# A change to a kernel

A Trainium2 kernel in raw Bass. Each change is traced through the code before it is run; then its result is given, and at the end why.

## The inputs

From the reference program:

~~~python
D_MODEL = 1024
BATCH = 1
SEQ = 128
DEPTH = 2
DEC_BATCH = 1
DEC_SEQ = 512
PAST_LEN = 128
GRID_W = 64
D_MIX = D_MODEL
D_ATTN = D_MIX // 2
D_CONV = D_MIX - D_ATTN
N_HEADS = 4
HEAD_DIM = D_ATTN // (2 * N_HEADS)
V_DIM = 2 * HEAD_DIM
CONV_W = 3
D_FF = 2816
ROPE_BASE = 10000.0
EPS = 1e-6
Q_BLOCK = 128
N_MOD = 6
D_IN = 3 * D_ATTN + 3 * D_CONV
SPLITS = (D_ATTN, 2 * D_ATTN, 3 * D_ATTN, 3 * D_ATTN + D_CONV, 3 * D_ATTN + 2 * D_CONV)
kernel_name = 'hybrid_diffattn_shortconv_dit_step'
_drawn_inputs = setup_inputs
def setup_inputs(seed: int = 0) -> dict:
    key = jax.random.key(seed)
    ks = jax.random.split(key, 24)
    f32 = jnp.float32
    nrm = lambda k, shape, s: jax.random.normal(k, shape, f32) * s
    return {
        'x_prompt': nrm(ks[0], (BATCH, SEQ, D_MODEL), 1.0),
        'x_sample': nrm(ks[1], (DEC_BATCH, DEC_SEQ, D_MODEL), 1.0),
        'cache_k': nrm(ks[2], (DEC_BATCH, DEPTH, PAST_LEN, N_HEADS, 2, HEAD_DIM), 1.0),
        'cache_v': nrm(ks[3], (DEC_BATCH, DEPTH, PAST_LEN, N_HEADS, V_DIM), 1.0),
        'c': nrm(ks[4], (DEC_BATCH, D_MODEL), 1.0),
        'c_ctx': nrm(ks[5], (D_MODEL,), 1.0),
        'w_mod': nrm(ks[6], (DEPTH, D_MODEL, N_MOD * D_MODEL), D_MODEL ** -0.5),
        'b_mod': nrm(ks[7], (DEPTH, N_MOD * D_MODEL), 0.02),
        'norm1_g': 1.0 + nrm(ks[8], (DEPTH, D_MODEL), 0.02),
        'w_in': nrm(ks[9], (DEPTH, D_MODEL, D_IN), D_MODEL ** -0.5),
        'q_norm_g': 1.0 + nrm(ks[10], (DEPTH, HEAD_DIM), 0.02),
        'k_norm_g': 1.0 + nrm(ks[11], (DEPTH, HEAD_DIM), 0.02),
        'lambda_q1': nrm(ks[12], (DEPTH, HEAD_DIM), 0.1),
        'lambda_k1': nrm(ks[13], (DEPTH, HEAD_DIM), 0.1),
        'lambda_q2': nrm(ks[14], (DEPTH, HEAD_DIM), 0.1),
        'lambda_k2': nrm(ks[15], (DEPTH, HEAD_DIM), 0.1),
        'subln_g': 1.0 + nrm(ks[16], (DEPTH, V_DIM), 0.02),
        'conv_w': nrm(ks[17], (DEPTH, CONV_W, D_CONV), CONV_W ** -0.5),
        'conv_norm_g': 1.0 + nrm(ks[18], (DEPTH, D_CONV), 0.02),
        'w_out': nrm(ks[19], (DEPTH, D_MIX, D_MODEL), D_MIX ** -0.5),
        'norm2_g': 1.0 + nrm(ks[20], (DEPTH, D_MODEL), 0.02),
        'w_up': nrm(ks[21], (DEPTH, D_MODEL, 2 * D_FF), D_MODEL ** -0.5),
        'ffn_conv_w': nrm(ks[22], (DEPTH, CONV_W, 2 * D_FF), CONV_W ** -0.5),
        'w_down': nrm(ks[23], (DEPTH, D_FF, D_MODEL), D_FF ** -0.5),
    }
def setup_inputs(seed=0):
    import zlib
    import numpy as np
    out = dict(_drawn_inputs(seed))
    spreads = {}
    factors = {'norm1_g': 2.932,
     'q_norm_g': 8.0,
     'lambda_q1': 3.171,
     'lambda_q2': 4.166,
     'lambda_k2': 5.615,
     'subln_g': 6.35,
     'conv_norm_g': 5.401,
     'norm2_g': 3.163}
    for name, (base, spread) in spreads.items():
        noise = np.random.default_rng([zlib.crc32(name.encode()), seed]).standard_normal(out[name].shape)
        drawn = base * np.exp(spread * noise) if base else spread * noise
        out[name] = __import__('jax').numpy.asarray(drawn.astype(out[name].dtype))
    for name, factor in factors.items():
        out[name] = (out[name] * factor).astype(out[name].dtype)
    return out
~~~

## The kernel

This version passes the check below. Parts that the changes do not touch are left out, as marked.

~~~python
import math
from contextlib import ExitStack
import concourse.bass as bass
import numpy as np
from concourse import mybir
F32 = mybir.dt.float32
F32R = mybir.dt.float32r
ALU = mybir.AluOpType
ACT = mybir.ActivationFunctionType
AX = mybir.AxisListType
ds = bass.ds
P = 128
# ... lines 13 to 15 left out
SEQ, DEC, PAST = 128, 512, 128
# ... lines 17 to 23 left out
SCALE = HD ** -0.5
T = 644
HALF = T // 2
C_PROMPT, C_SAMPLE = 1, 130
TOK_TILES = [C_PROMPT] + [C_SAMPLE + P * i for i in range(DEC // P)]
NT = len(TOK_TILES)
SEQS = [(C_PROMPT, SEQ, 0), (C_SAMPLE, DEC, 1)]
PIECES = [(C_PROMPT, SEQ, 0, C_PROMPT, 0), (C_SAMPLE, HALF - C_SAMPLE, 0, C_SAMPLE, 1),
# ... lines 32 to 38 stand in the diff
UC = 256
SLOT = KT * UC
CHUNKS = [12, 10]
CH0 = [0, 12]
Q_U, C_U, O_U = 0, 6, 12
UP_U = [16, 36]
DN_U = [28, 46]
N_SPLIT = 54
# ... lines 47 to 56 left out
def load_order():
    mod = [("mod", j) for j in range(MOD_LAYER)]
    split = [("split", n) for n in range(UP_U[0] + 2)]
# ... lines 60 to 67 left out
def raw_of(n):
    return ORDER.index(("split", n)) if n < UP_U[0] + 2 else n + MOD_LAYER - (2 if n < DN_U[0] + 2 else 0)
# ... lines 70 to 82 left out
def hybrid_step(nc, x_prompt, x_sample, cache_k, cache_v, c_sample, c_ctx, w_mod, b_mod, norm1_g, w_in, q_norm_g,
# ... lines 84 to 86 left out
    with ctx:
# ... lines 88 to 98 left out
        rms5 = sb("rms5", [P, NT])
        ssq = sb("ssq", [P, T])
        sq = sb("sq", [P, T])
        diag = sq
        tmp = sb("tmp", [P, 2, T])
        ident = sb("ident", [P, P])
        ones = sb("ones", [P, P])
# ... lines 106 to 111 left out
        gain = sb("gain", [P, KT, 2])
# ... lines 113 to 150 left out
        g_hi = sb("g_hi", [P, CHUNKS[0] * T], F32R, scope=mlp)
        g_lo = sb("g_lo", [P, CHUNKS[0] * T], F32R, scope=mlp)
# ... lines 153 to 162 left out
        ps = ctx.enter_context(nc.psum_tensor("ps", [P, 8, 512], F32))
# ... lines 164 to 174 left out
        row_read, modT_full, mod_ready = sem("row_read"), sem("modT_full"), sem("mod_ready")
# ... lines 176 to 200 left out
        up_read, taps_ready, silu_ready, gm_ready, gh_ready, g_ready = (
            sem(s) for s in ("up_read", "taps_ready", "silu_ready", "gm_ready", "gh_ready", "g_ready"))
# ... lines 203 to 219 left out
        def _(sp):
# ... lines 221 to 232 left out
            with sp.Fori(0, DEPTH) as l:
# ... lines 234 to 258 left out
                for r in range(2, len(ORDER)):
# ... lines 260 to 265 left out
                    elif n < UP_U[0]:
                        split_unit(n)
                    else:
                        up_unit(n % 2, n - UP_U[0])
# ... lines 270 to 272 left out
                free_of_split(UP_U[0] + 1)
                up_unit(1, 3)
                with sp.Fori(0, CHUNKS[0] // 2 - 2) as i:
                    for b in range(2):
                        sp.wait_ge(split_full[b], l * SPLIT_SLOT + ((UP_U[0] + 2) // 2 + 2) + i)
                        up_unit(b, 2 * i + (4 + b))
                for c in range(2):
                    if c == 1:
                        with sp.Fori(0, CHUNKS[1] // 2) as i:
                            for b in range(2):
                                sp.wait_ge(split_full[b], l * SPLIT_SLOT + (UP_U[1] // 2 + 1) + i)
                                up_unit(b, 2 * i + (CH0[1] + b))
                    if c == 0:
                        for i in range(2):
                            for b in range(2):
                                free_of_mod(MOD_LAYER - 1 + b) if i else free_of_split(DN_U[0] - 2 + b)
                                apart(sp)
                                load(b, w_down_v, l * (FF // P), CHUNKS[0], (2 * i + b) * P, P)
# ... lines 291 to 294 left out
                    with sp.Fori(0 if c else 2, 4) as i:
                        for b in range(2):
                            sp.wait_ge(split_full[b], l * SPLIT_SLOT + (DN_U[c] // 2 + 1) + i)
                            load(b, w_down_v, l * (FF // P) + CH0[c], CHUNKS[c], (2 * i + b) * P, P)
# ... lines 299 to 327 left out
        def _(pe):
            mm = nc.tensor.matmul
            def gemm(out, b, kt, width, col, mov_hi, mov_lo, first=True, last=True):
                wh = w_hi[:, b, 0:kt * width].rearrange("p (t n) -> p t n", n=width)
                wl = w_lo[:, b, 0:kt * width].rearrange("p (t n) -> p t n", n=width)
                for k in range(kt):
                    mm(out, wh[:, k, col:col + P], mov_hi(k), start=first and k == 0, stop=False)
                    mm(out, wh[:, k, col:col + P], mov_lo(k), start=False, stop=False)
                    ins = mm(out, wl[:, k, col:col + P], mov_hi(k), start=False, stop=last and k == kt - 1)
                return ins
            def mod_sum(l, h, u, b, landed_at):
                pe.wait_ge(raw_full[b], landed_at)
                if u == 0:
                    if l is not None:
                        pe.wait_ge(mod_ready, MOD_LAYER_G * l + h + MOD_PRE_G)
                    elif h:
                        pe.wait_ge(mod_ready, h)
                wu = raw[:, b, :].rearrange("p (t n) -> p t n", n=UC)
                for part in range(2):
                    for q in range(4):
                        k = 4 * part + q
                        ins = mm(ps[QUAD * q:QUAD * (q + 1), 7, u * UC:(u + 1) * UC], cT[:, k, :], wu[:, k, :],
                                 start=part == 0, stop=part == 1)
                ins.then_inc(mod_used, 1)
            def mod_turn(l, h):
                if l is None:
                    pe.wait_ge(row_read, h + 1)
                else:
                    pe.wait_ge(row_read, MOD_LAYER_G * l + h + (MOD_PRE_G + 1))
                    apart(pe)
                for t in range(4):
                    ins = mm(ps[:, 7, 2 * t:2 * t + 2], mod_row[:, t * P:(t + 1) * P], sel[:, :],
                             start=True, stop=True)
                ins.then_inc(modT_full, 1)
            def stat(l, which):
                pe.wait_ge(ssq_ready, 3 * l + (1 + which))
                for last, part in enumerate((ssq, sq)):
                    if last and which != 1:
# ... lines 366 to 379 stand in the diff
            pe.sem_inc(unit_done[0], 1)
            pe.sem_inc(unit_done[1], 1)
            def pre_sum(h):
                for u in range(2):
                    mod_sum(None, h, u, u, 32 * (h + 1))
            def x_sample(ks):
                for k in ks:
                    bank = (2 + k) % 5
# ... lines 388 to 405 left out
            mod_turn(None, 0)
# ... lines 407 to 412 left out
            mm(ps[:, 4, :], ones[0:1, :], brow[0:1, 0:512], start=True, stop=True).then_inc(setup_full, 1)
            mm(ps[:, 5, 0:256], ones[0:1, :], brow[0:1, 512:768], start=True, stop=True).then_inc(setup_full, 1)
# ... lines 415 to 417 left out
            mod_turn(None, 1)
# ... lines 419 to 421 left out
            mod_turn(None, 2)
            pre_sum(3)
            mod_turn(None, 3)
            with pe.Fori(0, DEPTH) as l:
                stat(l, 0)
                spread(l, 0)
                def qkv_unit(b, t, c0, signal, follow=False):
                    col = TOK_TILES[t]
                    wh = w_hi[:, b, :].rearrange("p (t n) -> p t n", n=UC)
                    wl = w_lo[:, b, :].rearrange("p (t n) -> p t n", n=UC)
                    out = ps[:, t, c0:c0 + UC]
                    for k in range(KT):
                        if follow:
                            pe.wait_ge(h_ready, (NORM1 + NORM2) * l + (t * KT + k + 1))
                        mm(out, h_hi[:, k, col:col + P], wh[:, k, :], start=k == 0, stop=False)
                        mm(out, h_hi[:, k, col:col + P], wl[:, k, :], start=False, stop=False)
                        ins = mm(out, h_lo[:, k, col:col + P], wh[:, k, :], start=False, stop=k == KT - 1)
                    if t == NT - 1:
                        ins.then_inc(unit_done[b], 1)
                    elif signal:
                        ins.then_inc(qkv_full, 1)
                def pair_steps(h, b, t):
                    u = t // 2
                    if t == 0:
                        mod_turn(l, h - 1)
                    elif t % 2:
                        slot = b if u == 0 else 1 - b
                        r2 = mod_raw(4 + 2 * b + u) // 2
# ... lines 450 to 456 stand in the diff
                    if (b, t) == (1, 0):
                        mod_sum(l, 0, 0, 0, landed(l, mod_raw(0)))
                    elif (b, t) == (1, 1):
                        mod_sum(l, 0, 1, 1, landed(l, mod_raw(1)))
                    elif (b, t) == (0, 2):
                        mod_turn(l, 0)
                    elif (b, t) == (0, 3):
                        mod_sum(l, 1, 0, 0, landed(l, mod_raw(2)))
                    elif (b, t) == (0, 4):
# ... lines 466 to 503 left out
                def qk_scores(i):
# ... lines 505 to 509 left out
                    for s in range(2):
# ... lines 511 to 514 left out
                        for j, (a, e) in enumerate(parts):
                            if s and j:
                                pe.wait_ge(bank3_first, (ROUNDS - NH) * l + (hd * (NT - 1) + t))
                            ins = mm(scores[:, s * N_KEY + a:s * N_KEY + e],
# ... lines 519 to 533 left out
                def pv(i):
# ... lines 535 to 540 left out
                    for j, kt in enumerate(tiles):
                        ins = mm(ps[:, 7, 0:VD], aT[:, j * P:(j + 1) * P], v[:, kt, hd * VD:(hd + 1) * VD],
# ... lines 543 to 545 left out
                for i in range(HALVES):
                    conv_half(i)
                    if i == 0:
                        mod_turn(l, 5)
# ... lines 550 to 563 left out
                def out_unit(n, b):
                    def chain(j, h, k0=0, k1=KT):
# ... lines 566 to 568 left out
                        for k in range(k0, k1):
                            if n == 0 and j == 0 and k >= 4:
                                pe.wait_ge(mix_ready, MIXN * l + (4 * h + k - 3))
                            hh, hl = (part[:, k, h * HALF:(h + 1) * HALF] for part in (h_hi, h_lo))
                            mm(out, wh[:, k, :], hh, start=k == 0, stop=False)
                            mm(out, wh[:, k, :], hl, start=False, stop=False)
                            ins = mm(out, wl[:, k, :], hh, start=False, stop=k == KT - 1)
# ... lines 576 to 594 left out
                    else:
                        for j in range(2):
                            pe.wait_ge(x_ready, 16 * l + (2 * n + j + 7))
                            chain(j, 0)
                            if j == 0:
                                mod_turn(l, n + 5)
# ... lines 601 to 609 left out
                mod_turn(l, 9)
                stat(l, 2)
                def up_half(b, h, follow=False):
                    w = [[half[:, b, s * KT * P:(s + 1) * KT * P].rearrange("p (t n) -> p t n", n=P)
                          for s in range(2)] for half in (w_hi, w_lo)]
                    for k in range(KT):
                        if follow:
                            pe.wait_ge(h_ready, (NORM1 + NORM2) * l + (NORM1 + KT * h + k + 1))
                        hh, hl = (part[:, k, h * HALF:(h + 1) * HALF] for part in (h_hi, h_lo))
                        for s in range(2):
                            out = ps[:, 4 * b + 2 * s + h, 0:HALF]
                            mm(out, w[0][s][:, k, :], hh, start=k == 0, stop=False)
                            mm(out, w[0][s][:, k, :], hl, start=False, stop=False)
                            ins = mm(out, w[1][s][:, k, :], hh, start=False, stop=k == KT - 1)
                    if h:
                        ins.then_inc(unit_done[b], 1)
                def up_pair_sum(h, u):
                    r = mod_raw(2 * h + u)
                    mod_sum(l, h, u, r % 2, landed(l, r))
                up_pair_sum(10, 0)
                up_pair_sum(10, 1)
                spread(l, 2)
                pe.wait_ge(split_full[0], usable(l, UP_U[0]))
# ... lines 633 to 648 stand in the diff
                    with pe.Fori(1 - c, CHUNKS[c] // 2) as i:
                        for b in range(2):
                            pe.wait_ge(split_full[b], l * SPLIT_SLOT + (UP_U[c] // 2 + 2) + i)
                            pe.wait_ge(up_read, 22 * l + 2 * i + (CH0[c] + b + 1))
                            if c and b:
                                pe.wait_ge(dn_read, 8 * l + (2 + 8))
                                apart(pe)
                            for h in range(2):
                                up_half(b, h)
                    def down(b, h, k0, k1):
                        kf = CHUNKS[c]
                        wh, wl = (half[:, b, 0:kf * P].rearrange("p (t n) -> p t n", n=P) for half in (w_hi, w_lo))
                        out = ps[:, 4 * b + h, 0:HALF]
                        for k in range(k0, k1):
                            gh, gl = (g[:, k * T + h * HALF:k * T + (h + 1) * HALF] for g in (g_hi, g_lo))
                            mm(out, wh[:, k, :], gh, start=k == 0, stop=False)
                            mm(out, wh[:, k, :], gl, start=False, stop=False)
                            ins = mm(out, wl[:, k, :], gh, start=False, stop=k == kf - 1)
# ... lines 667 to 670 left out
                            pe.wait_ge(dn_read, at(8 * l + (b + 1), i, 2))
                        else:
                            pe.wait_ge(x_ready, at(16 * l + (b + 15), i, 2))
                    last = CHUNKS[c] - 2
                    pe.wait_ge(g_ready, 22 * l + (CH0[c] + last))
                    for b in range(2):
                        pe.wait_ge(split_full[b], usable(l, DN_U[c] + b))
                        bank_read(b, None)
# ... lines 679 to 693 stand in the diff
                            bank_read(b, i)
                            for h in range(2):
                                down(b, h, 0, CHUNKS[c])
            for j in range(2 * NT):
                kh, t = divmod(j, NT)
                if j in YT_WAITS:
                    pe.wait_ge(x_ready, 16 * DEPTH + YT_WAITS[j])
                if j >= 8:
                    pe.wait_ge(yT_read, j - 7)
                for s in range(4):
                    ins = nc.tensor.transpose(ps[:, YT_BANKS[j], s * P:(s + 1) * P],
                                              x[:, 4 * kh + s, TOK_TILES[t]:TOK_TILES[t] + P], ident[:, :])
                ins.then_inc(yT_full, 1)
        @block.scalar
        def _(act):
            A = nc.scalar.activation
            def rows(l, h):
                act.wait_ge(mod_used, 2 * h + 2 if l is None else MOD_LAYER * l + (MOD_PRE + 2 * h + 2))
                A(mod_row[:, :], ps[:, 7, :], ACT.Copy).then_inc(row_read, 1)
# ... lines 713 to 737 left out
            rows(None, 0)
            act.wait_ge(lam_ready, 1)
            A(lam_s[:, :], lam_s[:, :], ACT.Exp).then_inc(lam_exp, 1)
            rows(None, 1)
            for k in range(KT):
                if k in (3, 5):
                    rows(None, 2 + k // 5)
# ... lines 745 to 747 left out
                elif k:
# ... lines 749 to 756 left out
            with act.Fori(0, DEPTH) as l:
                def split_hi(n, i=None, size=SLOT):
                    split_hi_of(l, n, i, size)
                def rms(which, scale):
                    act.wait_ge(sum_ready, 3 * l + (1 + which))
                    A(rms5[:, :], rms5[:, :], ACT.Sqrt, bias=eps[:, :], scale=scale).then_inc(rms_ready, 1)
                def norm_hi(base, k, dst_src, vec):
                    act.wait_ge(tmp_ready, NORMED * l + (base + k + 1))
                    for dst, src, s in dst_src:
# ... lines 766 to 779 stand in the diff
                        dst = kT[:, :, K_PAST:K_PAST + P]
                    elif n <= NT:
                        dst = qT[:, :, (n - 1) * P:n * P]
                    else:
                        t = n - 1 - NT
                        c0 = K_PROMPT if t == 0 else K_SAMPLE + (t - 1) * P
                        dst = kT[:, :, c0:c0 + P]
                    act.wait_ge(qkT_full, 11 * l + (n + 1))
# ... lines 788 to 804 left out
                for p in range(3):
                    for t in range(NT):
                        if t == NT - 1 and p:
                            rows(l, 2 * p)
                        if p:
                            qk_copy(1 + (p - 1) * NT + t)
                    split_hi(2 * p + 2)
                    if p == 0:
                        rows(l, 1)
# ... lines 814 to 819 stand in the diff
                        if t < NT - 1:
                            act.wait_ge(qkv_full, 12 * l + (4 * p + t + 1))
# ... lines 822 to 828 stand in the diff
                        split_hi(C_U + unit + 1)
                    if unit % 3 == 0:
                        if i == 12:
                            act.wait_ge(xb_read, 16 * l + 8)
                        if i % 4 == 3:
                            act.wait_ge(unit_done[unit % 2], done(l, C_U + unit))
                        else:
                            act.wait_ge(conv_full, 18 * l + (3 * unit + i % 4 + 1))
# ... lines 837 to 862 left out
                for t in range(NT):
                    c0 = TOK_TILES[t]
                    act.wait_ge(oT_full, NT * l + (t + 1))
                    A(h_hi[:, 0:4, c0:c0 + P], ps[:, OT_BANKS[t], :].rearrange("p (s n) -> p s n", n=P), ACT.Copy,
# ... lines 867 to 869 left out
                split_hi(C_U + 7)
                for h in range(2):
                    for k in range(4):
                        act.wait_ge(tmp_ready, NORMED * l + (NORM1 + 4 * h + k + 1))
                        for c0, n, hf, p0, s in PIECES:
                            if hf == h:
                                ins = A(h_hi[:, 4 + k, c0:c0 + n], tmp_h[:, k, p0:p0 + n], ACT.Copy)
# ... lines 877 to 882 left out
                for n in range(4):
                    square(2 * n)
                    rows(l, 6 + n)
                    square(2 * n + 1)
                    if n < 3:
                        split_hi(O_U + n + 2)
                rms(2, 1.0 / D)
                rows(l, 10)
                for h in range(2):
                    for k in range(KT):
# ... lines 893 to 899 stand in the diff
                    act.wait_ge(unit_done[b], at(done(l, n), i))
                    both = ps[:, 4 * b:4 * b + 4, 0:HALF]
                    A(ub[:, :, :].rearrange("p s (h n) -> p (s h) n", h=2), both, ACT.Copy)
                    for s in range(2):
                        w = V_FFN + V_FT + s * (V_FT // 2) + gate
                        ins = A(cen[:, s, :].rearrange("p (h n) -> p h n", h=2), both[:, 2 * s:2 * s + 2, :],
                                ACT.Copy, scale=vl[:, w:w + 1] if i is None else vl[:, ds(i * 2 + w, 1)])
                    ins.then_inc(up_read, 1)
                    split_hi(n + 2, i, nxt_size)
                    act.wait_ge(taps_ready, at(22 * l + (gate + 1), i, 2))
                    A(cen[:, 0, :], cen[:, 0, :], ACT.Silu).then_inc(silu_ready, 1)
                    act.wait_ge(gm_ready, at(22 * l + (gate + 1), i, 2))
                    A(g_hi[:, j * T:(j + 1) * T] if i is None else g_hi[:, ds(i * (2 * T) + j * T, T)],
                      gt[:, :], ACT.Copy).then_inc(gh_ready, 1)
                for c in range(2):
                    pairs = CHUNKS[c] // 2
                    with act.Fori(0, pairs - 1) as i:
                        for b in range(2):
# ... lines 918 to 923 stand in the diff
                                square(KT + b, i)
# ... lines 925 to 932 stand in the diff
                            if b == 0:
                                split_hi_of(l + 1, 0)
                        else:
                            split_hi(DN_U[c] + 6 + b + 2)
            for j in range(2 * NT):
                act.wait_ge(yT_full, j + 1)
                kh, t = divmod(j, NT)
                A(xin[:, t, kh * 512:(kh + 1) * 512], ps[:, YT_BANKS[j], :], ACT.Copy).then_inc(yT_read, 1)
        @block.vector
        def _(dve):
            V = nc.vector
            def mod_post(l, h):
                dve.wait_ge(modT_full, h + 1 if l is None else MOD_LAYER_G * l + (MOD_PRE_G + h + 1))
                if l is not None:
                    apart(dve)
                vec = h // 2 if l is None else (h // 2 + 2) % NMOD
                c0 = vec * KT + 4 * (h % 2)
                if l is None:
                    bias = vecs[:, 0, V_BMOD + c0:V_BMOD + c0 + 4]
                elif h < 8:
                    bias = vl[:, V_BMOD + c0:V_BMOD + c0 + 4]
                else:
                    bias = vecs[:, :, :].rearrange("p l n -> p (l n)")[
                        :, ds(((DEPTH - 1) - l) * V_N + (V_BMOD + c0), 4)]
                V.tensor_tensor(modv[:, vec, 4 * (h % 2):4 * (h % 2) + 4, :],
                                ps[:, 7, 0:8].rearrange("p (t s) -> p t s", s=2),
                                bias.unsqueeze(2).broadcast_to([P, 4, 2]), ALU.add).then_inc(mod_ready, 1)
# ... lines 960 to 964 left out
            V.memset(ones[:, :], 1.0)
# ... lines 966 to 970 left out
            dve.sem_inc(up_read, 2)
# ... lines 972 to 997 left out
            for l in range(DEPTH):
                V.tensor_scalar(vecs[:, l, V_SUB:V_SUB + 1], vecs[:, l, V_SUB:V_SUB + 1], 1.0 - LAM_INIT[l], None,
                                ALU.mult)
            lv = lamb[:, :, :, :].rearrange("p (a c) l n -> p a c (l n)", c=2)
            V.tensor_tensor(lamp[:, :, :, :].rearrange("p a l n -> p a (l n)"), lv[:, :, 0, :], lv[:, :, 1, :],
                            ALU.mult)
# ... lines 1004 to 1011 left out
            mod_post(None, 0)
# ... lines 1013 to 1024 left out
            mod_post(None, 1)
# ... lines 1026 to 1028 left out
            mod_post(None, 2)
            x_squares(range(3, 5))
            mod_post(None, 3)
# ... lines 1032 to 1035 left out
                V.tensor_tensor(w_lo[:, b, 0:size], raw[:, b, 0:size], w_hi[:, b, 0:size].bitcast(F32),
                                ALU.subtract).then_inc(split_full[b], 1)
            split_lo_of(0, 0)
            with dve.Fori(0, DEPTH) as l:
                def split_lo(n, i=None, size=SLOT):
                    split_lo_of(l, n, i, size)
                def gains(vec, gain_col):
                    V.scalar_tensor_tensor(out=gain[:, :, :], in0=modv[:, vec + 1, :, :], scalar=1.0,
                                           in1=vl[:, gain_col:gain_col + KT].unsqueeze(2).broadcast_to([P, KT, 2]),
# ... lines 1045 to 1051 stand in the diff
                    dve.drain()
                    for t in range(NT):
                        V.tensor_scalar(diag[:, t * P:(t + 1) * P], ident[:, :], rms5[:, t:t + 1], None, ALU.mult
                                        ).then_inc(diag_ready, 1)
                def norm_part(which, vec, base, t, slots, segs):
                    dve.wait_ge(rb_full, 3 * NT * l + (NT * which + t + 1))
                    apart(dve)
                    count = slots.shape[1]
                    for i in range(KT + LAG):
                        if i < KT:
                            if i >= count:
                                dve.drain()
# ... lines 1064 to 1070 stand in the diff
                            k = i - LAG
                            dve.wait_ge(hh_ready, NORMED * l + (base + k + 1))
                            for c, m, p0, s, h, ph in segs:
                                ins = V.scalar_tensor_tensor(
                                    out=h_lo[:, k, c:c + m], in0=slots[:, k % count, p0:p0 + m],
                                    scalar=modv[:, vec, k, s:s + 1], in1=h_hi[:, k, c:c + m].bitcast(F32),
                                    op0=ALU.add, op1=ALU.subtract)
                            ins.then_inc(h_ready, 1)
                    dve.drain()
                V.tensor_copy(vl[:, :], vecs[:, :, :].rearrange("p l n -> p (l n)")[:, ds(l * V_N, V_N)])
                V.tensor_copy(qkg_l[:, :, :], qkg[:, :, ds(l, 1), :].rearrange("p a l n -> p a (l n)"))
                V.tensor_copy(neglam_l[:, :], neglam[:, ds(l, 1)])
# ... lines 1083 to 1094 stand in the diff
                    V.tensor_tensor(rope_q[:, a, 0, :, :], rope[:, 0, :, :], g4, ALU.mult)
                    for m in range(2):
                        def member(ap, m):
                            return ap.rearrange("p (a m n) -> p a m n", m=2, n=16)[:, :, m, :]
                        V.tensor_tensor(member(rope_q[:, a, 1, :, :].rearrange("p t n -> p (t n)"), m),
                                        member(rope[:, 1, :, :].rearrange("p t n -> p (t n)"), m),
                                        g4.rearrange("p t (a m n) -> p t a m n", m=2, n=16)[:, :, :, 1 - m, :],
                                        ALU.mult)
# ... lines 1103 to 1106 left out
                    V.tensor_reduce(st8[:, n % 2, :], groups(sq[:, 0:D_ATTN]), axis=AX.X, op=ALU.add
                                    ).then_inc(qsum_ready, 1)
                for p in range(3):
                    if p:
                        split_lo(2 * p + 2)
                        mod_post(l, 2 * p)
                    for t in range(NT if p < 2 else 0):
                        n = NT * p + t
# ... lines 1115 to 1120 stand in the diff
                            group_sums(n)
                        dve.wait_ge(qrms_ready, 2 * NT * l + (n + 1))
                        V.reciprocal(st8[:, n % 2, :], st8[:, n % 2, :])
                        dve.drain()
                        V.tensor_tensor(groups(q), groups(q),
                                        st8[:, n % 2, :].unsqueeze(2).broadcast_to([P, 8, HD]), ALU.mult)
                        dve.drain()
                        if t < NT - 1:
                            group_sums(n + 1)
                        if t == 0:
                            V.tensor_tensor(groups(qn[:, 0, :]), groups(q),
                                            qkg_l[:, p, :].unsqueeze(1).broadcast_to([P, 8, HD]), ALU.mult
                                            ).then_inc(qk_ready, 1)
                            continue
                        V.tensor_tensor(groups(rt[:, 0, :]), groups(q),
                                        rope_q[:, p, 0, t - 1, :].unsqueeze(1).broadcast_to([P, 8, HD]), ALU.mult)
                        for m in range(2):
                            def member(ap, m):
                                return ap.rearrange("p (a m n) -> p a m n", m=2, n=16)[:, :, m, :]
                            sn = member(rope_q[:, p, 1, t - 1, :], m).unsqueeze(1).broadcast_to([P, 8, 2, 16])
                            V.tensor_tensor(member(rt[:, 1, :], m).rearrange("p (g a) n -> p g a n", a=2),
# ... lines 1142 to 1148 stand in the diff
                    pair, kind = divmod(unit, 3)
                    if 1 <= i < ROUNDS + 1:
                        r = (i - 1) % 2
                        w = P if (i - 1) % NT == 0 else N_KEY
                        dve.wait_ge(exp_done, ROUNDS * l + i)
                        V.reciprocal(rec[:, r, :], sums[:, r, :])
                        dve.drain()
                        V.tensor_tensor(rec[:, r, 1:2], rec[:, r, 1:2], neglam_l[:, :], ALU.mult)
                        V.tensor_scalar(probs[:, r, 0, 0:w], probs[:, r, 0, 0:w], rec[:, r, 0:1], None, ALU.mult)
                        dve.drain()
                        V.scalar_tensor_tensor(out=probs[:, r, 0, 0:w], in0=probs[:, r, 1, 0:w],
                                               scalar=rec[:, r, 1:2], in1=probs[:, r, 0, 0:w], op0=ALU.mult,
                                               op1=ALU.add).then_inc(a_ready, 1)
                    if i == ROUNDS + 2:
# ... lines 1163 to 1165 left out
                        V.tensor_tensor(o[:, :, :], o[:, :, :],
                                        ssq_o[:, :].unsqueeze(2).broadcast_to([P, ROUNDS, VD]),
                                        ALU.mult).then_inc(on_ready, 1)
# ... lines 1169 to 1175 left out
                    if kind == 1:
                        dve.wait_ge(cg_read, 8 * l + (4 * pair + i % 4 + 1))
                        V.tensor_tensor(z[:, cols], ps[:, h, 0:HALF], z[:, cols], ALU.mult).then_inc(xb_read, 1)
                        if h:
# ... lines 1180 to 1183 left out
                            V.tensor_scalar(tap[:, tile, :], z, cw(1), None, ALU.mult)
                            for j, off in ((0, 0), (2, 2)):
                                dve.drain()
                                V.scalar_tensor_tensor(out=tap[:, tile, 1:T - 1], in0=z[:, off:off + T - 2],
                                                       scalar=cw(j), in1=tap[:, tile, 1:T - 1], op0=ALU.mult,
                                                       op1=ALU.add)
                            dve.drain()
                    elif kind == 2:
                        k = 2 * pair + tile
                        V.tensor_tensor(y[:, k, cols], ps[:, h, 0:HALF], tap[:, tile, cols], ALU.mult
                                        ).then_inc(xb_read, 1)
                        if h:
                            dve.drain()
                            if k == 0:
                                V.tensor_tensor(ssq[:, :], y[:, k, :], y[:, k, :], ALU.mult)
                            else:
                                ins = V.tensor_tensor(sq[:, :], y[:, k, :], y[:, k, :], ALU.mult)
# ... lines 1201 to 1206 left out
                    if i < ROUNDS:
# ... lines 1208 to 1212 left out
                        V.tensor_scalar(nbias[:, i % 2, :], mx[:, i % 2, :], -SCALE, None, ALU.mult
                                        ).then_inc(max_ready, 1)
                    if i % 4 == 0 and unit:
                        split_lo(C_U + unit + 1)
                for t in range(NT):
                    c0 = TOK_TILES[t]
                    dve.wait_ge(oT_hi, NT * l + (t + 1))
                    V.scalar_tensor_tensor(out=h_lo[:, 0:4, c0:c0 + P],
                                           in0=ps[:, OT_BANKS[t], :].rearrange("p (s n) -> p s n", n=P),
                                           scalar=vl[:, V_SUB:V_SUB + 1],
                                           in1=h_hi[:, 0:4, c0:c0 + P].bitcast(F32),
                                           op0=ALU.mult, op1=ALU.subtract).then_inc(oT_read, 1)
                    if t == 2:
                        reciprocals(1)
                split_lo(C_U + 7)
                for h in range(2):
                    dve.wait_ge(rb_full, 3 * NT * l + (NT + (NT if h else 3)))
                    apart(dve)
                    segs = [(c0, n, p0) for c0, n, hf, p0, s in PIECES if hf == h]
                    for i in range(4 + LAG):
                        if i < 4:
# ... lines 1234 to 1240 stand in the diff
                            k = i - LAG
                            dve.wait_ge(hh_ready, NORMED * l + (NORM1 + 4 * h + k + 1))
                            for c0, n, p0 in segs:
                                ins = V.tensor_tensor(h_lo[:, 4 + k, c0:c0 + n], tmp_h[:, k, p0:p0 + n],
                                                      h_hi[:, 4 + k, c0:c0 + n].bitcast(F32), ALU.subtract)
                            ins.then_inc(mix_ready, 1)
                    dve.drain()
                def add_to_x(bank, vec, k, i, signal):
                    for c0, n, h, p0, s in PIECES:
                        g0 = (vec * KT + k) * 2 + s
                        gate = mf[:, g0:g0 + 1] if i is None else mf[:, ds(i * 4 + g0, 1)]
                        a = k * T + c0
                        xs = xf[:, a:a + n] if i is None else xf[:, ds(i * (2 * T) + a, n)]
                        ins = V.scalar_tensor_tensor(out=xs, in0=ps[:, bank + h, p0:p0 + n], scalar=gate, in1=xs,
                                                     op0=ALU.mult, op1=ALU.add)
# ... lines 1256 to 1264 left out
                for k in range(KT):
                    n = O_U + k // 2
                    if k % 2 == 0 and k:
                        mod_post(l, 5 + k // 2)
# ... lines 1269 to 1273 left out
                    if k < KT - 1:
                        add_square(k, None, k == KT - 2)
                    if k % 2 and k < KT - 1:
                        split_lo(n + 2)
                mod_post(l, 9)
                gains(3, V_N2)
                reciprocals(2)
                for h in range(2):
# ... lines 1282 to 1289 stand in the diff
                    for tap_i, off in ((0, 0), (2, 2)):
                        for s in range(2):
                            w = V_FFN + tap_i * V_FT + s * (V_FT // 2) + gate
                            ins = V.scalar_tensor_tensor(
                                out=cen[:, s, 1:T - 1], in0=ub[:, s, off:off + T - 2],
                                scalar=vl[:, w:w + 1] if i is None else vl[:, ds(i * 2 + w, 1)],
                                in1=cen[:, s, 1:T - 1], op0=ALU.mult, op1=ALU.add)
                        if tap_i == 0:
                            dve.drain()
                    ins.then_inc(taps_ready, 1)
                    split_lo(n + 2, i, nxt_size)
                    dve.wait_ge(silu_ready, at(22 * l + (gate + 1), i, 2))
                    V.tensor_tensor(gt[:, :], cen[:, 0, :], cen[:, 1, :], ALU.mult).then_inc(gm_ready, 1)
# ... lines 1303 to 1306 left out
                for c in range(2):
                    pairs = CHUNKS[c] // 2
                    with dve.Fori(0, pairs - 1) as i:
                        for b in range(2):
                            up_post(c, b, i, b, SLOT)
                    for b in range(2):
                        up_post(c, b, None, 2 * (pairs - 1) + b, CHUNKS[c] * P)
                    if c:
                        V.memset(ssq[:, :], 0.0)
                        dve.drain()
                    def down_post(b, i, j):
                        dve.wait_ge(unit_done[b], at(done(l, DN_U[c] + j), i))
# ... lines 1319 to 1324 stand in the diff
                            split_lo(DN_U[c] + b + 2, i, CHUNKS[c] * P)
                    for b in range(2):
                        down_post(b, None, 6 + b)
                        if c and b == 0:
# ... lines 1329 to 1336 stand in the diff
    inv = (10000.0 ** (-np.arange(nf, dtype=np.float32) / nf)).astype(np.float32)
    tok = np.arange(DEC)
    ang = np.concatenate([np.tile(pos.astype(np.float32)[:, None] * inv[None], (1, 2))
                          for pos in (tok // GRID_W, tok % GRID_W)], axis=1)
    sign = np.tile(np.repeat(np.float32([-1, 1]), nf), 2)
    both = np.stack([np.cos(ang), np.sin(ang) * sign]).astype(np.float32)
    assert both.shape == (2, DEC, 2 * half)
    return {"ident": np.eye(P, dtype=np.float32),
# ... lines 1345 to 1364 left out
~~~

## The check

Each version is built for the chip and then run in the instruction-level simulator with its race detector on. The run must end, and the outputs must be finite and agree with the reference within bounds. A version can fail by a data race, a semaphore race, a deadlock, NaN or inf, wrong values, a read of memory that it has not written, or a refusal by the build. The simulator fills memory that was never written with NaN and refuses most reads of bytes that still belong to an earlier tile.

## Change 1, to the kernel above

~~~diff
--- before.py
+++ after.py
@@ -32,7 +32,8 @@
           (HALF, C_SAMPLE + DEC - HALF, 1, 0, 1)]
 TILE_CUTS = [(t, max(c0, h * HALF) - c0, min(c0 + P, (h + 1) * HALF) - max(c0, h * HALF), h, max(c0 - h * HALF, 0))
              for t, c0 in enumerate(TOK_TILES) for h in range(2) if max(c0, h * HALF) < min(c0 + P, (h + 1) * HALF)]
-B_RMS, C_SUM = 5, 400
+B_RMS = [(5, 6), (5, 6), (3, 5)]
+B_SUM, C_SUM = 6, 400
 N_KEY = PAST + DEC
 TILE_SEQ = [0] + [1] * (DEC // P)
 K_PROMPT, K_PAST, K_SAMPLE = 0, SEQ, SEQ + PAST
@@ -366,14 +367,14 @@
                         pe.wait_ge(sq_ready, 16 * l + KT * (1 + which // 2))
                     for t in range(NT):
                         c0 = C_SUM + NT * last + t
-                        ins = mm(ps[:, B_RMS + 1, c0:c0 + 1], part[:, TOK_TILES[t]:TOK_TILES[t] + P], ones[:, 0:1],
+                        ins = mm(ps[:, B_SUM, c0:c0 + 1], part[:, TOK_TILES[t]:TOK_TILES[t] + P], ones[:, 0:1],
                                  start=True, stop=True)
                 ins.then_inc(stat_full, 1)
             def spread(l, which):
                 for t, off, n, h, p0 in TILE_CUTS:
                     if off == 0:
                         pe.wait_ge(diag_ready, 3 * NT * l + (NT * which + t + 1))
-                    ins = mm(ps[:, B_RMS + h, p0:p0 + n], ones[:, :], diag[:, t * P + off:t * P + off + n],
+                    ins = mm(ps[:, B_RMS[which][h], p0:p0 + n], ones[:, :], diag[:, t * P + off:t * P + off + n],
                              start=True, stop=True)
                     if off + n == P:
                         ins.then_inc(rb_full, 1)
@@ -450,7 +451,7 @@
                         mod_sum(l, h, u, slot,
                                 l * (32 * RAW_SLOT) + (h - b) * 48 + (32 * (RAW_PRE + 1 + r2) - 96))
                 pe.wait_ge(split_full[0], usable(l, 0))
-                for b, t in ((0, 0), (0, 1), (1, 0), (1, 1), (0, 2), (0, 3), (0, 4), (1, 2), (1, 3), (1, 4)):
+                for b, t in ((0, 0), (1, 0), (0, 1), (1, 1), (0, 2), (0, 3), (0, 4), (1, 2), (1, 3), (1, 4)):
                     if (b, t) == (1, 0):
                         pe.wait_ge(split_full[1], usable(l, 1))
                     qkv_unit(b, t, b * UC, b == 1, follow=b == 0)
@@ -633,16 +634,15 @@
                 pe.wait_ge(up_read, 22 * l + 1)
                 up_half(0, 0, follow=True)
                 mod_turn(l, 10)
-                up_half(0, 1, follow=True)
                 pe.wait_ge(split_full[1], usable(l, UP_U[0] + 1))
                 pe.wait_ge(up_read, 22 * l + 2)
                 up_half(1, 0)
+                up_half(0, 1, follow=True)
                 pe.wait_ge(mod_ready, MOD_LAYER_G * l + (MOD_PRE_G + 11))
                 apart(pe)
                 up_half(1, 1)
                 for c in range(2):
                     if c:
-                        mod_turn(l, 11)
                         pe.wait_ge(mod_ready, MOD_LAYER_G * l + (MOD_PRE_G + MOD_LAYER_G))
                         pe.wait_ge(dn_read, 8 * l + (2 + 7))
                     apart(pe)
@@ -679,15 +679,18 @@
                         down(b, 0, 0, last)
                         if b == 0:
                             down(b, 1, 0, last)
+                        if c == 0:
+                            if b == 0:
+                                pe.wait_ge(up_read, 22 * l + (2 + CHUNKS[0]))
+                            up_pair_sum(11, b)
                     pe.wait_ge(g_ready, 22 * l + (CH0[c] + CHUNKS[c]))
                     apart(pe)
                     down(0, 0, last, CHUNKS[c])
                     down(0, 1, last, CHUNKS[c])
                     down(1, 0, last, CHUNKS[c])
+                    if c == 0:
+                        mod_turn(l, 11)
                     down(1, 1, 0, CHUNKS[c])
-                    if c == 0:
-                        for u in range(2):
-                            up_pair_sum(11, u)
                     with pe.Fori(1, 4) as i:
                         for b in range(2):
                             pe.wait_ge(split_full[b], l * SPLIT_SLOT + (DN_U[c] // 2 + 2) + i)
@@ -766,14 +769,13 @@
                         ins = A(dst, src, ACT.Identity, bias=modv[:, vec, k, s:s + 1])
                     ins.then_inc(hh_ready, 1)
                 rms(0, 1.0 / D)
+                split_hi(1)
                 for t in range(NT):
                     for k in range(KT):
                         norm_hi(t * KT, k, [(h_hi[:, k, TOK_TILES[t]:TOK_TILES[t] + P], tmp_t[:, k, :],
                                              TILE_SEQ[t])], 0)
                         if t == 3 and k == 3:
                             rows(l, 0)
-                    if t == 1:
-                        split_hi(1)
                 def qk_copy(n):
                     bank = 5 if n == 0 else 5 + (n - 1) % NT % 2
                     if n == 0:
@@ -814,6 +816,8 @@
                     for t in range(2 if p == 0 else 0, NT):
                         if t == NT - 1 and p:
                             rows(l, 2 * p + 1)
+                        if t == min(3 + p, NT - 1):
+                            split_hi(2 * p + 3)
                         if p < 2:
                             item(p, t)
                             continue
@@ -822,7 +826,6 @@
                         else:
                             act.wait_ge(unit_done[1], done(l, 2 * p + 1))
                         A(v[:, t + (t > 0), :], ps[:, t, :], ACT.Copy).then_inc(v_ready, 1)
-                    split_hi(2 * p + 3)
                 for i in range(HALVES):
                     unit, tile, h = i // 4, (i % 4) // 2, i % 2
                     if i % 4 == 0 and unit:
@@ -893,7 +896,8 @@
                         norm_hi(NORM1 + MIXN + KT * h, k,
                                 [(h_hi[:, k, c0:c0 + n], tmp_h[:, k % 4, p0:p0 + n], s)
                                  for c0, n, hf, p0, s in PIECES if hf == h], 3)
-                split_hi(UP_U[0] + 1)
+                    if h == 0:
+                        split_hi(UP_U[0] + 1)
                 def up_post(c, b, i, j, nxt_size):
                     n = UP_U[c] + j
                     gate = CH0[c] + j
@@ -918,6 +922,8 @@
                             up_post(c, b, i, b, SLOT)
                     for b in range(2):
                         up_post(c, b, None, 2 * (pairs - 1) + b, CHUNKS[c] * P)
+                    if c == 0:
+                        rows(l, 11)
                     with act.Fori(0, 3) as i:
                         for b in range(2):
                             if c:
@@ -925,8 +931,6 @@
                             split_hi(DN_U[c] + b + 2, i, CHUNKS[c] * P)
                     if c:
                         A(junk[:, 0:1], eps[:, :], ACT.Sqrt)
-                    else:
-                        rows(l, 11)
                     for b in range(2):
                         if c:
                             square(KT + 6 + b)
@@ -1045,7 +1049,7 @@
                                            op0=ALU.add, op1=ALU.mult)
                 def reciprocals(which):
                     dve.wait_ge(stat_full, 3 * l + (1 + which))
-                    V.tensor_reduce(rms5[:, :], ps[:, B_RMS + 1, C_SUM:C_SUM + 2 * NT].rearrange(
+                    V.tensor_reduce(rms5[:, :], ps[:, B_SUM, C_SUM:C_SUM + 2 * NT].rearrange(
                         "p (a t) -> p t a", a=2), axis=AX.X, op=ALU.add).then_inc(sum_ready, 1)
                     dve.wait_ge(rms_ready, 3 * l + (1 + which))
                     V.reciprocal(rms5[:, :], rms5[:, :])
@@ -1064,7 +1068,7 @@
                             for c, m, p0, s, h, ph in segs:
                                 ins = V.scalar_tensor_tensor(
                                     out=slots[:, i % count, p0:p0 + m], in0=x[:, i, c:c + m],
-                                    scalar=gain[:, i, s:s + 1], in1=ps[:, B_RMS + h, ph:ph + m], op0=ALU.mult,
+                                    scalar=gain[:, i, s:s + 1], in1=ps[:, B_RMS[which][h], ph:ph + m], op0=ALU.mult,
                                     op1=ALU.mult)
                             ins.then_inc(tmp_ready, 1)
                         if i >= LAG:
@@ -1083,12 +1087,11 @@
                 dve.drain()
                 gains(0, V_N1)
                 reciprocals(0)
+                split_lo(1)
                 for t in range(NT):
                     norm_part(0, 0, t * KT, 2 if t < 2 else 4, tmp_t, [(TOK_TILES[t] + off, n, off, TILE_SEQ[t], h, p0)
                                                        for tile, off, n, h, p0 in TILE_CUTS if tile == t])
-                    if t == 1:
-                        split_lo(1)
-                    elif t == 3:
+                    if t == 3:
                         mod_post(l, 0)
                 for a in range(2):
                     g4 = qkg_l[:, a, :].unsqueeze(1).broadcast_to([P, 4, HD])
@@ -1115,6 +1118,7 @@
                         if t == 1 and p == 0:
                             split_lo(2)
                         if t == 3 + p:
+                            split_lo(2 * p + 3)
                             mod_post(l, 2 * p + 1)
                         q = qraw[:, n % 2, :]
                         if t == 0:
@@ -1142,7 +1146,8 @@
                                             member(q, 1 - m).rearrange("p (g a) n -> p g a n", a=2), sn, ALU.mult)
                         dve.drain()
                         V.tensor_tensor(qn[:, t, :], rt[:, 0, :], rt[:, 1, :], ALU.add).then_inc(qk_ready, 1)
-                    split_lo(2 * p + 3)
+                    if p == 2:
+                        split_lo(7)
                 mod_post(l, 5)
                 for i in range(HALVES):
                     unit, tile, h = i // 4, (i % 4) // 2, i % 2
@@ -1234,7 +1239,7 @@
                             for c0, n, p0 in segs:
                                 ins = V.scalar_tensor_tensor(out=tmp_h[:, i, p0:p0 + n], in0=y[:, i, c0:c0 + n],
                                                              scalar=vl[:, V_CNG + i:V_CNG + i + 1],
-                                                             in1=ps[:, B_RMS + h, p0:p0 + n],
+                                                             in1=ps[:, B_RMS[1][h], p0:p0 + n],
                                                              op0=ALU.mult, op1=ALU.mult)
                             ins.then_inc(tmp_ready, 1)
                         if i >= LAG:
@@ -1282,8 +1287,8 @@
                     norm_part(2, 3, NORM1 + MIXN + KT * h, 2 + 2 * h, tmp_h,
                               [(c0, n, p0, s, h, p0) for c0, n, hf, p0, s in PIECES if hf == h])
                     if h == 0:
+                        split_lo(UP_U[0] + 1)
                         mod_post(l, 10)
-                split_lo(UP_U[0] + 1)
                 def up_post(c, b, i, j, nxt_size):
                     n, gate = UP_U[c] + j, CH0[c] + j
                     dve.wait_ge(up_read, at(22 * l + (gate + 3), i, 2))
@@ -1319,6 +1324,8 @@
                         add_to_x(4 * b, 5, j, i, x_ready if c else dn_read)
                         if c and j < KT - 1:
                             add_square(KT + j, i, j == KT - 2)
+                    if c == 0:
+                        mod_post(l, 11)
                     with dve.Fori(0, 3) as i:
                         for b in range(2):
                             down_post(b, i, b)
@@ -1329,8 +1336,6 @@
                             split_lo_of(l + 1, 0)
                         if not c:
                             split_lo(DN_U[c] + 6 + b + 2)
-                    if not c:
-                        mod_post(l, 11)
 def _tables():
     half = HD // 2
     nf = HD // 4
~~~

### Trace

1. Hunks in order.
 - Constants: `B_RMS` becomes a table of bank pairs, (5,6), (5,6), (3,5); the column sums keep bank 6 as `B_SUM`.
 - `stat`/`spread`: the names follow; the `which=2` broadcast goes to banks 3 and 5.
 - PE QKV order: (1,0) moves before (0,1).
 - PE first up pair: `up_half(1,0)` moves before `up_half(0,1)`; `mod_turn(l,11)` leaves the head of c=1.
 - PE down: `up_pair_sum(11,b)` moves between the partial downs, `mod_turn(l,11)` before `down(1,1)`.
 - ACT: `split_hi(1)` before the norm loop; `split_hi(2p+3)` inside the t loop; `split_hi(17)` after half 0; `rows(l,11)` before the down splits.
 - DVE: the matching `split_lo` moves; `mod_post(l,11)` before the `down_post` loop; `B_RMS[...]` reads.

2. Bank table. HALF = 322, so tiles 0 and 1 lie in half 0, tile 2 is cut 64/64, and tiles 3 and 4 lie in half 1. `norm_part(2, 3, ..., 2 + 2 * h, ...)` waits for `rb_full` 3 for half 0 and 5 for half 1. After 3, PE writes only the half-1 bank (5) while DVE reads bank 3, so they stay apart. Is bank 3 still being read from the output projection when `spread(l,2)` writes it? `spread` waits for `diag_ready`, which follows `dve.drain()` after all the `add_to_x` work. The writer and reader both index by `which`, and the mix reads `B_RMS[1][h]`. All printed uses are converted.

3. First up pair. `out = ps[:, 4 * b + 2 * s + h, 0:HALF]` gives banks (0,0): 0,2; (1,0): 4,6; (0,1): 1,3; (1,1): 5,7. With the old table, (1,0) before half 1 was normalized would overwrite bank 6, the half-1 broadcast. Now that broadcast is in bank 5. Bank 6 holds only the sums, which DVE reads in `reciprocals(2)` before the diagonals. Bank 3 is overwritten by (0,1) only after `h_ready` for half 1, k=0, which DVE raises after `norm_part` of half 0 has drained. Bank 5 is overwritten by (1,1), after (0,1) has waited for half 1, k=7. Bank 7 in (1,1) still waits for `mod_ready` of `mod_post(l,10)`. (1,0) reads half-0 columns, and (0,0) waited for all eight k of those. No overlap remains.

4. Can the new position of unit 17 deadlock? ACT runs norm half 0, then `split_hi(17)`, then half 1. DVE runs half 0, `split_lo(17)`, `mod_post(l,10)`, half 1. PE runs (0,0), `mod_turn(l,10)`, then waits for `split_full[1]`. `rows(l,10)` precedes half 0 on ACT, so `mod_turn` can run. Slot 1 of `w_hi` was last used by unit 15, whose results were needed for `stat(l,2)`. The chain closes without a loop.

5. QKV order. (1,0) writes bank 0, columns 256 to 511, after (0,0) waited for `h_ready` of tile 0; likewise (1,1) after (0,1). Signals come from b=1 in the unchanged order t=0,1,2,3, so `qkv_full` 4p+t+1 keeps its meaning. (1,0) needs `split_full[1]` for unit 1; ACT does `split_hi(1)` right after `rms(0)`, DVE `split_lo(1)` right after `reciprocals(0)`, and neither needs PE beyond the previous layer's last down. Could raw slot 1 be held by a modulation load? In the earlier version too, `mod_sum(l,0,0)` ran after the unit-1 wait, so unit 1 cannot lie behind it. `mod_turn(l,0)` at (0,2) needs `rows(l,0)` at ACT t=3, k=3, which depends on DVE norms, not on later PE work.

6. Splits in the t loops.
 - p=0: t runs 2,3,4, so `split_hi(3)` is at t=3. It needs unit 1 done, which is PE (1,4). At p=0 each tile writes its own bank, so the printed steps need no ACT item. `rows(l,1)` is already past, so modulation loads 0 to 3 are consumed. DVE does `split_lo(3)` at t=3, where `group_sums(3)` had already waited at t=2 for ACT's item(0,3), issued after the split.
 - p=1: `split_hi(5)` at t=4, after `rows(l,3)`; it needs PE (1,4), whose modulation sums at t=1 and t=3 are earlier. DVE does `split_lo(5)` at t=4, then `mod_post(l,3)`. That needs PE's p=2 (0,0), which uses unit 4, split at the start of p=1.
 - p=2: min(5,4)=4, so `split_hi(7)` is at t=4 after `rows(l,5)`; unit 5's finish is what the v copy there also waits for. DVE's t loop is empty, so `if p == 2: split_lo(7)` supplies it.
 Each unit is split once on each engine, in the same order per slot, so the counts hold. The load order lines are left out; raw slots used by `mod_sum` (mods 0 and 2 in slot 0, later pairs alternating) fit unit 3 lying before mod 4.

7. Modulation group 11, PE side. The last up units of chunk 0 wrote bank 7. Is it read out before `mod_sum` writes? `pe.wait_ge(up_read, 22 * l + (2 + CHUNKS[0]))` is 22l+14: two initial increments plus twelve ACT reads, and each increment follows both reads of the banks. `mod_sum` with u=0 also waits for `mod_ready` of group 10. The open down sums are in banks 0, 1 and 4, so the `first_mm` clears in bank 7 leave them alone; the Trainium skill's PSUM page says that a clear covers one bank and the quadrants written.

8. Group 11, other engines. The raw loads sit after units 28 and 29 (`raw_of` subtracts 2 below 30). `free_of_mod(MOD_LAYER-1+b)` gates units 30 and 31, so they need these sums. The sums need the splits of 28 and 29, done in the last `up_post` calls. ACT then runs `rows(l,11)`, satisfied by PE before its second `g_ready` wait. ACT's last `gh_ready` precedes `rows`, so DVE can raise g_ready 12. PE `mod_turn(l,11)` waits for `row_read`, DVE's `mod_post(l,11)` waits for `modT_full`, then drains units. PE proceeds with `down(1,1)` without needing DVE. No cycle.

9. Bank 7 later. PE at c=1 keeps `pe.wait_ge(mod_ready, ... MOD_LAYER_G)` before further ups, so DVE's read of columns 0 to 7 is finished. `mod_post(11)` writes modv vector (5+2)%6 = 1, which printed code reads only in `gains(0, ...)` of the next layer; the downs use vector 5. `mod_row` is rewritten after `mod_used`, raised by PE after `mod_turn(l,10)`.

10. Same-engine hazards on DVE. The moved `split_lo` and `mod_post` touch `w_lo`, raw and modv only. Neighbouring reads still have their drains: `norm_part` ends in `dve.drain()`, and `reciprocals` drains before the diagonals. The removed splits were not the only separation of any printed dependent pair.

11. Weighing: no fault was found. The riskiest access is `up_half(1,0)` writing bank 6 while half 1 is being normalized; the pair `(3, 5)` in `B_RMS` closes it. The next is bank 7 for group 11, closed by the `up_read` wait at 22l+14. Residual doubt lies in the unseen load order and in `apart`. The forecast is a pass.

Verdict before the run: it passes the check (chance of passing: 83 in 100).

### Result

The version passed the check.

## Why change 1 passed

A near version failed with a data race:

~~~text
PsumBankConflict: PSUM bank conflict (core 0): PE WRITE(ps) and the earlier Activation READ(ps) both use PSUM bank 7, partitions 0-31, and nothing orders them: the earlier instruction is Activation instruction #383 and engine PE is only synchronized with Activation instructions through #378.
Prior Instruction I-6167 : ACT Activation out=[dt.float32@tmp_set+644:[[1288, 128], [1, 644]]] in=[dt.float32@ps_set+3072:[[4096, 128], [512, 2], [1, 322]], 0, dt.float32@vl_set+205:[[260, 128], [1, 1]], 0] func=ActivationFunctionType.Copy  update:S[up_read]++1
[cut]
~~~

From that version to this one:

~~~diff
--- before.py
+++ after.py
@@ -681,4 +681,6 @@
                             down(b, 1, 0, last)
                         if c == 0:
+                            if b == 0:
+                                pe.wait_ge(up_read, 22 * l + (2 + CHUNKS[0]))
                             up_pair_sum(11, b)
                     pe.wait_ge(g_ready, 22 * l + (CH0[c] + CHUNKS[c]))
~~~

The riskiest place is group 11's modulation sum, now placed between the partial downs. `mod_sum` writes bank 7, in partition quadrants. The last chunk-0 up unit, gate 11, also left bank 7 for ACT to read.

At b == 0 the waits passed so far reach only `g_ready` 22l+10 and the split of unit 28. ACT issues that split after gate 10's reads but before gate 11's. The line that covers gate 11 is `pe.wait_ge(up_read, 22 * l + (2 + CHUNKS[0]))`, or 22l+14: `dve.sem_inc(up_read, 2)` plus twelve increments. At b == 1 the split of unit 29 already follows those reads, so one wait suffices.

The near version lacks exactly this wait. Its message names an ACT Copy from `ps_set+3072`, which is 6 × 512, with step 512 and count 2: banks 6 and 7, updating `up_read`. That is `up_post`'s second scaled copy, for b = 1. The part of the message shown prints no PE instruction; by the code it is `up_pair_sum(11, 0)`, PE's first write to bank 7 after gate 11's up unit.

In the kernel before the change, the sums came after both the wait for the split of unit 29 and the 22l+12 `g_ready` wait, either of which protected them. The deciding rule, in the message and on the Trainium skill's PSUM page, is that two engines' accesses to one bank and quadrant must be ordered. A chip run of the near version: not run.

The trace in hindsight. The forecast was right. Step 7 decided it: it asked whether bank 7 was read out and closed this with 22l+14, which recounts correctly.

Two side remarks are false, both harmless. Step 5: "neither needs PE beyond the previous layer's last down"; `split_hi(1)` follows `rms(0)`, which waits for `sum_ready`, and that needs PE's `stat(l, 0)`. Step 10: the moved calls touch "`w_lo`, raw and modv only"; `split_lo` also reads `w_hi`, and `mod_post` also reads `ps[:, 7, 0:8]` and a bias.

Step 6 rested on left-out lines for `item` and for the p=2 `mod_turn(l, 3)`, and step 8 on the bodies of the load gates. The pass settles those orders for the simulator only.

To carry over. When a matmul group is moved ahead of a later wait, list which engine reads of its PSUM bank that wait had covered, and check that a wait at the new place counts up to the last of them.
